# A change to a kernel

A Trainium2 kernel in Tile. Each change is traced through the code before it is run; then its result is given, and at the end why.

## The inputs

From the reference program:

~~~python
D_MODEL = 1024
BATCH = 1
SEQ = 512
DEPTH = 1
MIX_WIDTH = 512
FOX_HEAD_DIM = 64
FOX_HEADS = MIX_WIDTH // FOX_HEAD_DIM
FOX_BLOCK = 128
HGRN_KEY_DIM = 64
HGRN_HEADS = MIX_WIDTH // HGRN_KEY_DIM
HGRN_VAL_DIM = MIX_WIDTH // HGRN_HEADS
HGRN_CHUNK = 64
RWKV_HEAD_DIM = 64
RWKV_HEADS = MIX_WIDTH // RWKV_HEAD_DIM
RWKV_DECAY_RANK = 64
RWKV_ICLR_RANK = 64
RWKV_VRES_RANK = 32
RWKV_GATE_RANK = 128
RWKV_LN_EPS = 64e-5
N_BRANCH = 3
D_FF = 2816
CONV_WIDTH = 3
NORM_EPS = 1e-6
MASK_VALUE = -1e30
LOG_FLOOR = 1e-30
FOX_SIZES = (MIX_WIDTH, MIX_WIDTH, MIX_WIDTH, FOX_HEADS)
HGRN_SIZES = (MIX_WIDTH, MIX_WIDTH, MIX_WIDTH, MIX_WIDTH)
RWKV_SIZES = (MIX_WIDTH, MIX_WIDTH, MIX_WIDTH, RWKV_DECAY_RANK, RWKV_ICLR_RANK, RWKV_GATE_RANK)
GATE_SIZES = (D_MODEL, D_MODEL, D_MODEL)
GROUP_SIZES = (sum(FOX_SIZES), sum(HGRN_SIZES), sum(RWKV_SIZES), sum(GATE_SIZES))
N_IN = sum(GROUP_SIZES)
kernel_name = 'hybrid_fox_hgrn2_rwkv7_block'
_first_inputs = setup_inputs
~~~

The reference program's inputs, by name, type and shape:

~~~text
x: float32 [1, 512, 1024]
c: float32 [1, 1024]
w_ada: float32 [1, 1024, 6144]
b_ada: float32 [1, 6144]
norm1_g: float32 [1, 1024]
norm2_g: float32 [1, 1024]
w_in: float32 [1, 1024, 8456]
fox_b_f: float32 [1, 8]
fox_q_gain: float32 [1, 64]
fox_k_gain: float32 [1, 64]
hgrn_lb: float32 [1, 512]
hgrn_o_gain: float32 [1, 64]
rwkv_mu: float32 [1, 1792]
rwkv_w0: float32 [1, 512]
rwkv_w2: float32 [1, 64, 512]
rwkv_a0: float32 [1, 512]
rwkv_a2: float32 [1, 64, 512]
rwkv_g2: float32 [1, 128, 512]
rwkv_k_k: float32 [1, 512]
rwkv_k_a: float32 [1, 512]
rwkv_r_k: float32 [1, 8, 64]
rwkv_ln_w: float32 [1, 512]
rwkv_ln_b: float32 [1, 512]
rwkv_vres_down: float32 [0, 1024, 32]
rwkv_vres_mu: float32 [0, 32]
rwkv_v0: float32 [0, 512]
rwkv_v2: float32 [0, 32, 512]
w_branch: float32 [1, 3, 512, 1024]
w_out: float32 [1, 1024, 1024]
w_up: float32 [1, 1024, 5632]
conv_w: float32 [1, 3, 5632]
conv_b: float32 [1, 5632]
w_down: float32 [1, 2816, 1024]
~~~

## The kernel

This version passes the check below. Parts that the changes do not touch are left out, as marked.

~~~python
import math
from contextlib import ExitStack
import concourse.bass as bass
import concourse.tile as tile
from concourse import mybir
from concourse._compat import with_exitstack
F32 = mybir.dt.float32
F32R = mybir.dt.float32r
I32 = mybir.dt.int32
AF = mybir.ActivationFunctionType
ALU = mybir.AluOpType
AX = mybir.AxisListType
PSUM = bass.MemoryType.PSUM
DRAM = bass.MemoryType.DRAM
D, S, W, DFF = 1024, 512, 512, 2816
FOX0, HG0, RW0, GA0 = 0, 1544, 3592, 5384
EXPM = math.exp(-0.5)
CONST_COLS = [("ident", 128), ("sel", 128), ("gmask0", 128), ("gmask1", 128), ("tri", 128), ("bones", 128),
              ("hind", 2), ("half16", 2), ("half32", 2), ("id64", 64), ("sel8", 8), ("i16", 256), ("causal", 512)]
CONST_OFF, _o = {}, 0
for _n, _w in CONST_COLS:
    CONST_OFF[_n] = (_o, _o + _w)
    _o += _w
NCONST = _o
EARLY = 256
LEVELS = (1, 2, 4, 8, 16, 32)
ROWS = [("b_ada", 48), ("norm1_g", 8), ("norm2_g", 8), ("rwkv_mu", 14), ("rwkv_w0", 4), ("rwkv_a0", 4),
        ("rwkv_k_k", 4), ("rwkv_k_a", 4), ("rwkv_r_k", 4), ("rwkv_ln_w", 4), ("rwkv_ln_b", 4),
        ("hgrn_lb", 4), ("c", 8), ("fox_q_gain", 1), ("fox_k_gain", 1), ("hgrn_o_gain", 1), ("fox_b_f", 1)]
ROW_OFF, _o = {}, 0
for _n, _w in ROWS:
    ROW_OFF[_n] = _o
    _o += _w
NROWS = _o
@with_exitstack
def block_kernel(ctx: ExitStack, tc: tile.TileContext, I, out, dbg=None, upto=99):
    nc = tc.nc
    sync, v, s, g, pe = nc.sync, nc.vector, nc.scalar, nc.gpsimd, nc.tensor
    P = 128
    cp = ctx.enter_context(tc.tile_pool(name="c", bufs=1))
    hp = ctx.enter_context(tc.tile_pool(name="h", bufs=1))
    wp = ctx.enter_context(tc.tile_pool(name="w", bufs=3))
    bp = ctx.enter_context(tc.tile_pool(name="b", bufs=1))
    dp = ctx.enter_context(tc.tile_pool(name="d", bufs=1, space=DRAM))
    psm = ctx.enter_context(tc.tile_pool(name="psm", bufs=3, space=PSUM))
    psb = ctx.enter_context(tc.tile_pool(name="psb", bufs=5, space=PSUM))
    NP2 = 62
    WB = (3, 6, 6)
    LO_POOL = 3
    ADAB = 4
    LAT = (0.5, 2.5)
    MORDER = (1, 0, 2)
    cnt = [0]
    def nm(n):
        cnt[0] += 1
        return f"{n}_{cnt[0]}"
    def T2(n, shape=(P, 512), dt=F32):
        return bp.tile(list(shape), dt, tag="p2", bufs=NP2, name=nm(n))
    def small(n, shape, bufs=2):
        return bp.tile(list(shape), F32, tag="sm_" + n, bufs=bufs, name=nm(n))
    clk = [0.0]
    def mm(o, lhsT, rhs, start=True, stop=True):
        n = rhs.free_size() if hasattr(rhs, "free_size") else math.prod(rhs.shape[1:])
        if rhs.dtype == F32R:
            clk[0] += n / 2400
        else:
            half = (0.5 if lhsT.shape[0] <= 64 else 1.0) * (0.25 if math.prod(lhsT.shape[1:]) <= 32 else 1.0)
            clk[0] += half * max(0.17, n / 600)
        pe.matmul(o, lhsT=lhsT, rhs=rhs, start=start, stop=stop)
    def transpose(o, i, idn):
        clk[0] += 0.11 if i.shape[0] > 64 else 0.07
        pe.transpose(o, i, idn)
    avail = {}
    def need(*keys):
        for k in keys:
            while k not in avail:
                yield None
        t = max(avail[k][0] for k in keys) - clk[0]
        if t > 0:
            yield t
        return [avail[k][1] for k in keys]
    def post(key, val, lat=0.0):
        avail[key] = (clk[0] + lat, val)
    def run(streams):
        live = [[gen, 0.0, False] for gen in streams]
        while live:
            done = False
            for st in live:
                if st[1] > clk[0] + 1e-9:
                    continue
                c0, n0 = clk[0], len(avail)
                try:
                    lat = next(st[0])
                except StopIteration:
                    live.remove(st)
                    done = True
                    break
                if lat is None and c0 == clk[0] and n0 == len(avail):
                    continue
                lat = lat or 0.0
                st[1] = clk[0] + (lat * LAT[0] + LAT[1] if lat else 0.0)
                done = True
                break
            if not done:
                later = [st[1] for st in live if st[1] > clk[0] + 1e-9]
                assert later, "streams wait for each other"
                clk[0] = min(later)
    def PSM():
        return psm.tile([P, 512], F32, tag="mm", name=nm("mm"))
    def PSB():
        return psb.tile([P, 512], F32, tag="br", name=nm("br"))
    def dump(name, ap_sb, ap_dram):
        if dbg is not None and name in dbg:
            sync.dma_start(ap_dram(dbg[name]), ap_sb)
    def bc(ap, axis, shape):
        return ap.unsqueeze(axis).broadcast_to(list(shape))
    def as3(t, b):
        return t.rearrange("p (a b) -> p a b", b=b)
    con = cp.tile([P, NCONST], F32, name="con")
    lmask = cp.tile([P, 6, 64], I32, name="lmask")
    sync.dma_start(con[:, 0:EARLY], I["consts"][:, 0:EARLY])
    def K(n):
        a, b = CONST_OFF[n]
        return con[:, a:b]
    ident = K("ident")
    rows = cp.tile([P, 128], F32, name="rows")
    g.memset(rows, 0.0)
    for n, w in ROWS:
        o = ROW_OFF[n]
        src = I[n]
        q = sync if n in ("c", "b_ada", "norm1_g") else s
        if n == "fox_b_f":
            q.dma_start(rows[o:o + 1, 0:8], src)
        elif w == 1:
            for hh in range(2):
                q.dma_start(rows[o:o + 1, hh * 64:hh * 64 + 64], src)
        else:
            src = src.rearrange("l (a b) -> (l a) b", b=128) if n != "rwkv_r_k" else src.rearrange(
                "l (a e) d -> (l a) (e d)", e=2)
            q.dma_start(rows[o:o + w, :], src)
    ps0 = PSB()
    pe.transpose(ps0[:, :128], rows, ident)
    cols = cp.tile([P, 128], F32, name="cols")
    v.tensor_copy(cols, ps0[:, :128])
    def C(n, j=0, k=1):
        o = ROW_OFF[n] + j
        return cols[:, o:o + k]
    neghalf = cp.tile([P, 64], F32, name="neghalf")
    g.memset(neghalf, -0.5)
    xt = [[T2("x") for _ in range(2)] for _ in range(4)]
    sig_c = small("sigc", [P, 8])
    s.activation(sig_c, C("c", 0, 8), AF.Sigmoid)
    cs = small("cs", [P, 8])
    v.tensor_tensor(out=cs, in0=sig_c, in1=C("c", 0, 8), op=ALU.mult)
    cb = cp.tile([P, 8, 32], F32, name="cb")
    v.tensor_copy(cb, bc(cs, 2, [P, 8, 32]))
    modc = cp.tile([P, 48], F32, name="modc")
    def ada_load(j):
        raws = []
        for k in range(8):
            raw = wp.tile([P, 512], F32, tag="ada", bufs=ADAB, name=nm("ada"))
            sync.dma_start(raw, I["w_ada"][0, k * P:(k + 1) * P, j * 512:(j + 1) * 512])
            raws.append(raw)
        return raws
    def ada_mm(raws, ps):
        for k in range(8):
            q = k % 4
            mm(ps[32 * q:32 * q + 32, :], cb[:, k, :], raws[k], k < 4, k >= 4)
            yield 0.0
    def ada_cols(j, part):
        ps = PSB()
        for q in range(4):
            mm(ps[:, q:q + 1], part[:, q * P:(q + 1) * P], K("sel")[:, 0:1])
        v.tensor_tensor(out=modc[:, 4 * j:4 * j + 4], in0=ps[:, 0:4], in1=C("b_ada", 4 * j, 4), op=ALU.add)
    def ada_first(j):
        ps = PSB()
        for _ in ada_mm(ada_load(j), ps):
            pass
        part = T2("adap")
        v.tensor_copy(part, ps)
        ada_cols(j, part)
    ada_first(2)
    ada_first(0)
    for tt in range(4):
        for hf in range(2):
            sync.dma_start(xt[tt][hf], I["x"][0, tt * P:(tt + 1) * P, hf * 512:(hf + 1) * 512])
    ada_first(3)
    ada_first(1)
    sync.dma_start(con[:, EARLY:], I["consts"][:, EARLY:])
    sync.dma_start(lmask, I["masks"].rearrange("p (a b) -> p a b", b=64))
    tri = K("tri")
    def rstd_of(ss, n, eps, dst, w):
        g.tensor_scalar(out=dst, in0=ss, scalar1=1.0 / n, scalar2=eps, op0=ALU.mult, op1=ALU.add)
        g.tensor_tensor(out=dst, in0=dst, in1=neghalf[:, :w], op=ALU.pow)
    hhi = hp.tile([P, 8, 512], F32R, tag="hhi", name="hhi")
    hlo = hp.tile([P, 8, 512], F32R, tag="hlo", name="hlo")
    def norm_transposed(xsrc, gname, sc_j, sh_j, hi, lo):
        sc = small("scg", [P, 8])
        v.scalar_tensor_tensor(out=sc, in0=modc[:, sc_j:sc_j + 8], scalar=1.0, in1=C(gname, 0, 8),
                               op0=ALU.add, op1=ALU.mult)
        xn = []
        for tt in range(4):
            ss = small("ss", [P, 2], 4)
            for hf in range(2):
                junk = T2("junk")
                s.activation(junk, xsrc[tt][hf], AF.Square, accum_out=ss[:, hf:hf + 1])
            v.tensor_tensor(out=ss[:, 0:1], in0=ss[:, 0:1], in1=ss[:, 1:2], op=ALU.add)
            r = small("r", [P, 1], 4)
            rstd_of(ss[:, 0:1], D, 1e-6, r, 1)
            pair = []
            for hf in range(2):
                t = T2("xn")
                v.tensor_scalar_mul(t, xsrc[tt][hf], r)
                pair.append(t)
            xn.append(pair)
        for k in range(8):
            ps = PSB()
            for tt in range(4):
                pe.transpose(ps[:, tt * P:(tt + 1) * P], xn[tt][k // 4][:, (k % 4) * P:(k % 4 + 1) * P], ident)
            hf32 = T2("hf")
            s.activation(hf32, ps, AF.Identity, bias=modc[:, sh_j + k:sh_j + k + 1], scale=sc[:, k:k + 1])
            v.tensor_copy(hi[:, k, :], hf32)
            v.tensor_tensor(out=lo[:, k, :], in0=hf32, in1=hi[:, k, :].bitcast(F32), op=ALU.subtract)
    norm_transposed(xt, "norm1_g", 8, 0, hhi, hlo)
    for k in range(8):
        dump("h", hhi[:, k, :].bitcast(F32), lambda d: d[k * P:(k + 1) * P, :])
    nld = [0]
    def split(raw, shape, leng):
        hi = wp.tile(list(shape), F32R, tag="whi", bufs=WB[1], name=nm("whi"))
        lo = wp.tile(list(shape), F32R, tag="wlo", bufs=WB[2], name=nm("wlo"))
        s.activation(hi, raw, AF.Copy)
        (g if leng == "g" else v).tensor_tensor(out=lo, in0=raw, in1=hi.bitcast(F32), op=ALU.subtract)
        return hi, lo
    def load(src, r0, nr, c0, ncol):
        nld[0] += 1
        sh = [P, nr // P, ncol]
        raw = wp.tile(sh, F32, tag="raw", bufs=WB[0], name=nm("raw"))
        sync.dma_start(raw, src[r0:r0 + nr, c0:c0 + ncol].rearrange("(k p) n -> p k n", p=P))
        return split(raw, sh, "g" if nld[0] % LO_POOL == 0 else "v")
    def load8(src, c0):
        out_ = []
        for hf in range(2):
            hi, lo = load(src, hf * 512, 512, c0, P)
            out_ += [(hi[:, k, :], lo[:, k, :]) for k in range(4)]
        return out_
    def mm3(ps, lh, ll, rh, rl, first, last):
        mm(ps, lh, rh, first, False)
        mm(ps, lh, rl, False, False)
        mm(ps, ll, rh, False, last)
    w_in = I["w_in"][0]
    HS = [slice(0, 64), slice(64, 128)]
    def chunk_tokens(src, dst):
        ps = PSB()
        for tt in range(4):
            transpose(ps[:, tt * P:(tt + 1) * P], src[:, tt * P:(tt + 1) * P], ident)
        for par in range(2):
            pv = ps[HS[par]].rearrange("p (c e b) -> p c e b", e=2, b=64)
            for hh in range(2):
                for d in dst:
                    s.activation(d(hh, par), pv[:, :, hh, :], AF.Copy)
    def head_rstd(pss, n, eps, dst):
        v.tensor_scalar(out=dst, in0=pss, scalar1=1.0 / n, scalar2=eps, op0=ALU.mult, op1=ALU.add)
        g.tensor_tensor(out=dst, in0=dst, in1=neghalf[:, :dst.shape[-1]], op=ALU.pow)
    def head_spread(rn):
        rnx = T2("rnx")
        v.tensor_copy(as3(rnx, 64), bc(rn, 2, [P, 8, 64]))
        return rnx
    def head_bcast(rnx):
        psr = PSB()
        for tt in range(4):
            transpose(psr[:, tt * P:(tt + 1) * P], rnx[:, tt * P:(tt + 1) * P], ident)
        return psr
    def head_ss(sq):
        pss = PSB()
        for tt in range(4):
            mm(pss[:, 2 * tt:2 * tt + 2], sq[:, tt * P:(tt + 1) * P], K("hind"))
        return pss[:, 0:8]
    lbm = small("lbm", [P, 4])
    lbe = small("lbe", [P, 4])
    lbr = small("lbr", [P, 4])
    lb = small("lb", [P, 4])
    omlb = small("omlb", [P, 4])
    v.tensor_tensor(out=lbm, in0=C("hgrn_lb", 0, 4), in1=C("hgrn_lb", 0, 4), op=ALU.subtract)
    s.activation(lbe, lbm, AF.Exp)
    v.reciprocal(lbr, lbe)
    v.tensor_tensor(out=lbr, in0=lbr, in1=lbe, op=ALU.mult)
    v.tensor_tensor(out=lb, in0=lbr, in1=lbr, op=ALU.subtract)
    v.tensor_scalar(out=omlb, in0=lb, scalar1=-1.0, scalar2=1.0, op0=ALU.mult, op1=ALU.add)
    def split_y(y):
        hi, lo = T2("yhi", dt=F32R), T2("ylo", dt=F32R)
        s.activation(hi, y, AF.Copy)
        g.tensor_tensor(out=lo, in0=y, in1=hi.bitcast(F32), op=ALU.subtract)
        return hi, lo
    def hgrn(gi):
        sig, q = yield from need(("hf", gi), ("hq", gi))
        gate = T2("gate")
        v.tensor_scalar(out=gate, in0=sig, scalar1=omlb[:, gi:gi + 1], scalar2=lb[:, gi:gi + 1],
# ... lines 298 to 306 left out
        for c in range(8):
            mm(psd[0:64, 2 * c:2 * c + 2], pr[:, c * 64:(c + 1) * 64], K("hind"))
        dg = small("dg", [P, 8])
        pdv = psd[0:64, 0:16].rearrange("p (c e) -> p c e", e=2)
        for hh in range(2):
# ... lines 312 to 335 left out
        V = T2("V", [P, 8, 64])
        kt = T2("ktok", [P, 8, 64])
        for src, dst in ((vi, V), (kb, kt)):
# ... lines 339 to 341 left out
        ps = PSB()
# ... lines 343 to 351 left out
        ps = PSB()
# ... lines 353 to 361 left out
        ss = small("oss", [P, 8])
# ... lines 363 to 369 left out
        ps = PSB()
# ... lines 371 to 391 left out
                v.scalar_tensor_tensor(out=t, in0=ps, scalar=C("hgrn_o_gain"), in1=sg, op0=ALU.mult, op1=ALU.mult)
        post((n, gi), t, 1.5)
    ncum = dp.tile([2, 8, 512], F32, name="ncum")
    qg8 = small("qg8", [P, 1], 1)
    v.tensor_scalar(out=qg8, in0=C("fox_q_gain"), scalar1=0.125, scalar2=0.0, op0=ALU.mult, op1=ALU.add)
# ... lines 397 to 400 left out
        ps = PSB()
        for ip, part in enumerate((hhi, hlo)):
# ... lines 403 to 409 left out
        ps = PSB()
        mm(ps[0:8, :], K("sel8"), fp)
        z = T2("z", [8, 512])
        v.tensor_scalar(out=z, in0=ps[0:8, :], scalar1=C("fox_b_f")[0:8, :], scalar2=0.0, op0=ALU.add, op1=ALU.add)
# ... lines 414 to 417 left out
        s.activation(nz, nz, AF.Ln, bias=1.0)
# ... lines 419 to 428 left out
    def fox_evac(n, gi, ps):
        raw = T2(n)
        s.activation(raw, ps, AF.Copy)
        post((n, gi), raw, 1.0)
    def fox(gi):
        rn = small("qkr", [P, 2, 8])
        raws = yield from need(("fq", gi), ("fk", gi))
# ... lines 436 to 442 left out
        QK = []
# ... lines 444 to 461 left out
        ps = PSB()
        for tt in range(4):
            transpose(ps[:, tt * P:(tt + 1) * P], vc[:, tt * P:(tt + 1) * P], ident)
        V = T2("fv")
# ... lines 466 to 468 left out
        for tt in range(4):
            n = (tt + 1) * P
            PTs, Ls = [], []
            for hh in range(2):
                QT, KT = QK[hh], QK[2 + hh]
                ps = PSB()
                mm(ps[:, :n], QT[:, tt * P:(tt + 1) * P], KT[:, :n])
                L = T2("L")
# ... lines 477 to 494 left out
            for hh in range(2):
# ... lines 496 to 498 left out
                PT = T2("PT")
# ... lines 500 to 520 left out
    ones64 = cp.tile([P, 64], F32, name="ones64")
# ... lines 522 to 525 left out
    v.tensor_scalar(out=omka, in0=C("rwkv_k_a", 0, 4), scalar1=-1.0, scalar2=1.0, op0=ALU.mult, op1=ALU.add)
    def rwkv_evac(n, j, ps):
        t = T2(n)
        s.activation(t, ps, AF.Identity, scale=omu[:, j:j + 1], bias=0.0)
        v.scalar_tensor_tensor(out=t[:, 1:], in0=ps[:, :511], scalar=C("rwkv_mu", j), in1=t[:, 1:],
                               op0=ALU.mult, op1=ALU.add)
        lat = 1.8
        if n == "rwa":
            s.activation(t[0:64, :], t[0:64, :], AF.Tanh)
            lat = 2.5
        if n == "rg":
            s.activation(t, t, AF.Sigmoid)
            lat = 2.5
        post((n, j % 4 if j < 12 else 0), t, lat)
    def f2(ap):
        return ap.rearrange("p a b -> p (a b)")
    def dview(t, off, dims):
        flat = t if len(t.shape) == 1 else t.rearrange("a b -> (a b)")
        base = flat[0:1]
        return bass.AP(base.tensor, base.offset + off, dims)
    def rwkv_a(gi):
# ... lines 547 to 553 left out
        s.activation(a, psa, AF.Sigmoid, bias=C("rwkv_a0", gi))
# ... lines 555 to 557 left out
        s.activation(sg, psw, AF.Sigmoid, bias=C("rwkv_w0", gi))
        sq = T2("ksq")
        s.activation(sq, kx, AF.Square, scale=C("rwkv_k_k", gi))
# ... lines 561 to 576 left out
        s.activation(wx, sg, AF.Exp, scale=-EXPM)
        wi = T2("wi")
        s.activation(wi, cum, AF.Exp, scale=EXPM)
        s.activation(cum, cum, AF.Exp, scale=-EXPM)
# ... lines 581 to 588 left out
        AR, BK = [], []
        for hf in range(2):
# ... lines 591 to 601 left out
        rk = T2("rk")
        v.scalar_tensor_tensor(out=rk, in0=rx, scalar=C("rwkv_r_k", gi), in1=kx, op0=ALU.mult, op1=ALU.mult)
        yield 3.0
        G, BT = [[None, None], [None, None]], []
        Ld = T2("Ld", [P, 8, 64])
        for hf in range(2):
# ... lines 608 to 616 left out
        d1 = dp.tile([8 * 8320], F32, tag="d1", bufs=2, name=nm("d1"))
        for hh in range(2):
# ... lines 619 to 622 left out
        XZ = T2("XZ", [64, 2, 16, 16])
        X = XZ[:, 0, :, :]
# ... lines 625 to 631 left out
        for hh in range(2):
# ... lines 633 to 648 left out
        d2 = dp.tile([2, 8 * 2048], F32, tag="d2", bufs=2, name=nm("d2"))
# ... lines 650 to 653 left out
        UV = [T2("UV", [P, 4, 2, 64]) for _ in range(2)]
        MV = [T2("MV", [P, 4, 2, 64]) for _ in range(2)]
# ... lines 656 to 658 left out
        Q = [slice(32 * q, 32 * q + 32) for q in range(4)]
# ... lines 660 to 664 left out
        ps = PSB()
# ... lines 666 to 671 left out
        ps = PSB()
# ... lines 673 to 683 left out
        ps = PSB()
# ... lines 685 to 688 left out
        for hh in range(2):
            s.activation(Y32[Q[2 * hh + 1]], ps[Q[2 * hh + 1], 0:256].rearrange("p (c j) -> p c j", j=32), AF.Copy)
        yield 0.8
        ps = PSB()
# ... lines 693 to 695 left out
        for hh in range(2):
# ... lines 697 to 702 left out
    def rwkv_b(gi):
# ... lines 704 to 767 left out
        ps = PSB()
        for c in range(8):
            for hh in range(2):
                mm(ps[HS[hh], c * 64:(c + 1) * 64], xc[HS[hh], c, :], ident[HS[hh], HS[hh]])
        psg = PSB()
        mm(psg, g2[:, gs], sgl)
        y = T2("yr")
        s.activation(y, ps, AF.Identity, scale=C("rwkv_ln_w", gi), bias=C("rwkv_ln_b", gi))
        yield 0.7
        v.tensor_tensor(out=y, in0=y, in1=bv, op=ALU.add)
        v.tensor_tensor(out=y, in0=y, in1=psg, op=ALU.mult)
        yield 1.2
        dump("yr", y, lambda d: d[gi * P:(gi + 1) * P, :])
        post(("y", 2, gi), y, 0.0)
    gt1 = [T2("gt1") for _ in range(2)]
    gt2 = [T2("gt2") for _ in range(2)]
    mg = []
    def proj(c0, evac, *arg, after=None):
        def compute(w):
            ps = PSM()
            for k in range(8):
                mm3(ps, w[k][0], w[k][1], hhi[:, k, :], hlo[:, k, :], k == 0, k == 7)
                yield 0.0
            evac(*arg, ps)
        return lambda: load8(w_in, c0), compute, after
    def gate_evac(key, ps):
        t = T2("gt")
        s.activation(t, ps, AF.Sigmoid)
        post(key, t)
    def ysplit(i):
        def compute(_):
            for k in range(4):
                y, = yield from need(("y", i, k))
                hi, lo = T2("yhi", dt=F32R), T2("ylo", dt=F32R)
                s.activation(hi, y, AF.Copy)
                (g if k % 2 else v).tensor_tensor(out=lo, in0=y, in1=hi.bitcast(F32), op=ALU.subtract)
                post(("ys", i, k), (hi, lo))
        return lambda: None, compute, [("y", i, k) for k in range(4)]
    def merge(i, mt, first):
        def compute(w):
            whi, wlo = w
            y = []
            for k in range(4):
                y += yield from need(("ys", i, k))
            ps = PSM()
            for k in range(4):
                mm3(ps, whi[:, k, :], wlo[:, k, :], y[k][0], y[k][1], k == 0, k == 3)
                yield 0.0
            gt, = yield from need(("gate", i, mt))
            if first:
                mg.append(T2("mg"))
                v.tensor_tensor(out=mg[mt], in0=ps, in1=gt, op=ALU.mult)
            else:
                v.tensor_tensor(out=gt, in0=ps, in1=gt, op=ALU.mult)
                g.tensor_tensor(out=mg[mt], in0=mg[mt], in1=gt, op=ALU.add)
        return lambda: load(I["w_branch"][0, i], 0, 512, mt * P, P), compute, [("y", i, k) for k in range(4)] + [("gate", i, mt)]
    ones = cp.tile([P, P], F32, name="ones")
    g.memset(ones, 1.0)
    def ada_stream():
        yield 60.0
        for j in (6, 7, 8, 9, 4, 5, 10, 11):
            raws = ada_load(j)
            acc = T2("adac")
            yield 3.0
            for k in range(8):
                if k == 0:
                    v.tensor_scalar(out=acc, in0=raws[k], scalar1=cs[:, 0:1], scalar2=0.0, op0=ALU.mult, op1=ALU.add)
                else:
                    v.scalar_tensor_tensor(out=acc, in0=raws[k], scalar=cs[:, k:k + 1], in1=acc, op0=ALU.mult, op1=ALU.add)
                yield 3.0
            ps = PSB()
            if 6 <= j < 10:
                for q in range(4):
                    mm(ps[:, q:q + 1], acc[:, q * P:(q + 1) * P], ones[:, 0:1])
                v.tensor_tensor(out=modc[:, 4 * j:4 * j + 4], in0=ps[:, 0:4], in1=C("b_ada", 4 * j, 4), op=ALU.add)
            else:
                bb = T2("bb")
                sync.dma_start(bb, I["b_ada"][0:1, j * 512:(j + 1) * 512].partition_broadcast(P)[:, 0, :])
                mm(ps, ones, acc)
                dst = (gt1 if j < 6 else gt2)[j % 2]
                v.tensor_tensor(out=dst, in0=ps, in1=bb, op=ALU.add)
            yield 3.0
    def big(jobs):
        def pick():
            for i, job in enumerate(jobs):
                if all(k in avail for k in job[2]):
                    del jobs[i]
                    return job, job[0]()
            return None
        nxt = None
        while jobs or nxt:
            if nxt is None:
                nxt = pick()
            if nxt is None:
                yield None
                continue
            cur, nxt = nxt, pick()
            yield from cur[0][1](cur[1])
            yield 0.0
    jobs = [proj(RW0 + 12 * P, rwkv_evac, "rwa", 12, after=[])]
    for gi in range(4):
        def gate(n):
            return [(n, gi - 1)] if gi else []
        for n, j in (("rk", 4 + gi), ("rr", gi), ("rv", 8 + gi)):
            jobs.append(proj(RW0 + j * P, rwkv_evac, n, j, after=gate("rwkv_a")))
        for n, o in (("hf", 512), ("hq", 0), ("hi", 1024), ("hg", 1536)):
            jobs.append(proj(HG0 + o + gi * P, hgrn_evac, n, gi, after=gate("hgrn")))
        if gi == 0:
            jobs.append(proj(RW0 + 13 * P, rwkv_evac, "rg", 13, after=[]))
        for n, o in (("fq", 0), ("fk", 512), ("fv", 1024)):
            jobs.append(proj(FOX0 + o + gi * P, fox_evac, n, gi, after=gate("fox")))
    first, late = True, [("fox", 3)]
    for i in MORDER:
        jobs.append(ysplit(i))
        jobs += [proj(GA0 + i * D + mt * P, gate_evac, ("gate", i, mt), after=late) for mt in range(8)]
        late = late + [("y", i, k) for k in range(4)]
        jobs += [merge(i, mt, first) for mt in range(8)]
        first = False
    def each(f):
        for gi in range(4):
            post((f.__name__, gi), None)
            yield from f(gi)
    def foxes():
        yield from fox_decay()
        yield from each(fox)
    run([each(rwkv_b), each(rwkv_a), each(hgrn), foxes(), ada_stream(), big(jobs)])
    for k in range(8):
        dump("mg", mg[k], lambda d: d[k * P:(k + 1) * P, :])
    mhi = hp.tile([P, 8, 512], F32R, tag="hhi", name="mhi")
    mlo = hp.tile([P, 8, 512], F32R, tag="hlo", name="mlo")
    for k in range(8):
        s.activation(mhi[:, k, :], mg[k], AF.Copy)
        v.tensor_tensor(out=mlo[:, k, :], in0=mg[k], in1=mhi[:, k, :].bitcast(F32), op=ALU.subtract)
    wo = []
    for k in range(8):
        for q in range(2):
            raw = wp.tile([P, 512], F32, tag="raw", bufs=WB[0], name=nm("wo"))
            sync.dma_start(raw, I["w_out"][0, k * P:(k + 1) * P, q * 512:(q + 1) * 512])
            hi, lo = T2("wohi", dt=F32R), T2("wolo", dt=F32R)
            s.activation(hi, raw, AF.Copy)
            (g if q else v).tensor_tensor(out=lo, in0=raw, in1=hi.bitcast(F32), op=ALU.subtract)
            wo.append((hi, lo))
    x1 = [[T2("x1") for _ in range(2)] for _ in range(4)]
    for tt in range(4):
        for hf in range(2):
            sync.dma_start(x1[tt][hf], I["x"][0, tt * P:(tt + 1) * P, hf * 512:(hf + 1) * 512])
    for tt in range(4):
        tsl = slice(tt * P, (tt + 1) * P)
        for q in range(2):
            ps = PSM()
            for k in range(8):
                mm3(ps, mhi[:, k, tsl], mlo[:, k, tsl], wo[2 * k + q][0], wo[2 * k + q][1], k == 0, k == 7)
            t = T2("t1")
            v.tensor_tensor(out=t, in0=ps, in1=gt1[q], op=ALU.mult)
            xs = x1[tt][q]
            g.tensor_tensor(out=xs, in0=xs, in1=t, op=ALU.add)
    for tt in range(4):
        for q in range(2):
            dump("x1", x1[tt][q], lambda d: d[tt * P:(tt + 1) * P, q * 512:(q + 1) * 512])
    h2hi = hp.tile([P, 8, 512], F32R, tag="hhi", name="h2hi")
    h2lo = hp.tile([P, 8, 512], F32R, tag="hlo", name="h2lo")
    norm_transposed(x1, "norm2_g", 32, 24, h2hi, h2lo)
    cw_rows = T2("cw_rows", [44, 4, 128])
    s.dma_start(cw_rows[:, 0:3, :], I["conv_w"][0].rearrange("w (j p) -> j w p", p=P))
    s.dma_start(cw_rows[:, 3, :], I["conv_b"][0].rearrange("(j p) -> j p", p=P))
    cw = cp.tile([P, 4, 44], F32, name="cw")
    ps = PSB()
    for i in range(4):
        pe.transpose(ps[:, i * 44:(i + 1) * 44], cw_rows[:, i, :], ident[0:44, 0:44])
    v.tensor_copy(cw, as3(ps[:, 0:176], 44))
    w_up = I["w_up"][0]
    ACT = []
    for j in range(22):
        us = []
        for part in range(2):
            jj = part * 22 + j
            w = load8(w_up, jj * P)
            ps = PSM()
            for k in range(8):
                mm3(ps, w[k][0], w[k][1], h2hi[:, k, :], h2lo[:, k, :], k == 0, k == 7)
            u = T2("u")
            s.activation(u, ps, AF.Identity, scale=cw[:, 2, jj:jj + 1], bias=cw[:, 3, jj:jj + 1])
            v.scalar_tensor_tensor(out=u[:, 1:], in0=ps[:, :511], scalar=cw[:, 1, jj:jj + 1], in1=u[:, 1:], op0=ALU.mult, op1=ALU.add)
            v.scalar_tensor_tensor(out=u[:, 2:], in0=ps[:, :510], scalar=cw[:, 0, jj:jj + 1], in1=u[:, 2:], op0=ALU.mult, op1=ALU.add)
            us.append(u)
        sg = T2("sg")
        s.activation(sg, us[1], AF.Sigmoid)
        v.tensor_tensor(out=us[1], in0=us[1], in1=sg, op=ALU.mult)
        v.tensor_tensor(out=us[0], in0=us[0], in1=us[1], op=ALU.mult)
        ahi, alo = T2("ahi", dt=F32R), T2("alo", dt=F32R)
        s.activation(ahi, us[0], AF.Copy)
        v.tensor_tensor(out=alo, in0=us[0], in1=ahi.bitcast(F32), op=ALU.subtract)
        ACT.append((ahi, alo))
    acc = [PSM() for _ in range(3)] + [PSB() for _ in range(5)]
    w_down = I["w_down"][0]
    for k in range(22):
        for q in range(2):
            whi, wlo = load(w_down, k * P, P, q * 512, 512)
            for tt in range(4):
                tsl = slice(tt * P, (tt + 1) * P)
                mm3(acc[tt * 2 + q], ACT[k][0][:, tsl], ACT[k][1][:, tsl], whi[:, 0, :], wlo[:, 0, :], k == 0, k == 21)
    for tt in range(4):
        for q in range(2):
            t = T2("t2")
            v.tensor_tensor(out=t, in0=acc[tt * 2 + q], in1=gt2[q], op=ALU.mult)
            xs = x1[tt][q]
            v.tensor_tensor(out=t, in0=xs, in1=t, op=ALU.add)
            sync.dma_start(out[0, tt * P:(tt + 1) * P, q * 512:(q + 1) * 512], t)
def _constants(np):
    i = np.arange(128)
    c = {}
    c["ident"] = np.eye(128)
    sel = np.zeros((128, 128))
    sel[::32, :] = 1
    c["sel"] = sel
    sp, tp = i[:, None] % 64, i[None, :] % 64
    rho = i[None, :] >= 64
    m = np.where(rho, sp <= tp, sp < tp).astype(np.float64)
    off = (i[:, None] % 64) // 16 != (i[None, :] % 64) // 16
    for hh in range(2):
        own = (i[:, None] // 64 == hh) & (i[None, :] < 64)
        c[f"gmask{hh}"] = np.where(own & ~off, 0.0, m)
    c["half16"] = (i[:, None] % 32) // 16 == np.arange(2)[None, :]
    c["half32"] = (i[:, None] % 64) // 32 == np.arange(2)[None, :]
    c["tri"] = i[:, None] <= i[None, :]
    c["bones"] = (i[:, None] // 64) == (i[None, :] // 64)
    c["hind"] = (i[:, None] // 64) == np.arange(2)[None, :]
    c["id64"] = (i[:, None] % 64) == np.arange(64)[None, :]
    c["sel8"] = (i[:, None] % 32) == np.arange(8)[None, :]
    c["i16"] = np.broadcast_to(np.eye(16).reshape(1, 256), (128, 256))
    c["causal"] = np.concatenate([np.zeros((128, 384)), np.where(i[None, :] > i[:, None], -1e30, 0.0)], axis=1)
    con = np.concatenate([np.asarray(c[n], np.float32).reshape(128, w) for n, w in CONST_COLS], axis=1)
    masks = []
    s_, t_ = i[:, None] % 64, np.arange(64)[None, :]
    for mm in LEVELS:
        masks.append((s_ // (2 * mm) == t_ // (2 * mm)) & (t_ % (2 * mm) >= mm) & (s_ % (2 * mm) < mm))
    return np.ascontiguousarray(con), np.ascontiguousarray(np.concatenate(masks, axis=1).astype(np.int32))
_INS = ['x', 'c', 'w_ada', 'b_ada', 'norm1_g', 'norm2_g', 'w_in', 'fox_b_f', 'fox_q_gain', 'fox_k_gain',
        'hgrn_lb', 'hgrn_o_gain', 'rwkv_mu', 'rwkv_w0', 'rwkv_w2', 'rwkv_a0', 'rwkv_a2', 'rwkv_g2',
        'rwkv_k_k', 'rwkv_k_a', 'rwkv_r_k', 'rwkv_ln_w', 'rwkv_ln_b', 'w_branch', 'w_out', 'w_up',
        'conv_w', 'conv_b', 'w_down']
def kernel(**inputs):
# ... lines 1010 to 1013 left out
    from concourse.bass_utils import run_bass_kernel_spmd as _run
    nc = _bacc.Bacc("TRN2", target_bir_lowering=False, num_devices=1)
    arrays, aps = {}, {}
    feeds = {n: _np.ascontiguousarray(inputs[n]) for n in _INS}
    feeds["consts"], feeds["masks"] = _constants(_np)
    for name, a in feeds.items():
        arrays[f"in_{name}_dram"] = a
        aps[name] = nc.dram_tensor(f"in_{name}_dram", a.shape, _mybir.dt.from_np(a.dtype), kind="ExternalInput").ap()
    out = nc.dram_tensor("out_0_dram", (1, S, D), F32, kind="ExternalOutput").ap()
    with _tile.TileContext(nc) as tc:
        block_kernel(tc, aps, out)
    r = _run(nc, [arrays], core_ids=[0])
    return r.results[0]["out_0_dram"]
~~~

## The check

Each version is built for the chip and then run in the instruction-level simulator with its race detector on. The run must end, and the outputs must be finite and agree with the reference within bounds. A version can fail by a data race, a semaphore race, a deadlock, NaN or inf, wrong values, a read of memory that it has not written, or a refusal by the build. The simulator fills memory that was never written with NaN and refuses most reads of bytes that still belong to an earlier tile. Tile gives a tile its slot at its first write; tiles of one tag take their slots in the order in which the code first writes them, while other ready work may be reordered; a deadlock over slots is found when the kernel is built.

## Change 1, to the kernel above

~~~diff
--- before.py
+++ after.py
@@ -15,23 +15,23 @@
 D, S, W, DFF = 1024, 512, 512, 2816
 FOX0, HG0, RW0, GA0 = 0, 1544, 3592, 5384
 EXPM = math.exp(-0.5)
-CONST_COLS = [("ident", 128), ("sel", 128), ("gmask0", 128), ("gmask1", 128), ("tri", 128), ("bones", 128),
+CONST_COLS = [("ident", 128), ("gmask0", 128), ("gmask1", 128), ("bones", 128),
               ("hind", 2), ("half16", 2), ("half32", 2), ("id64", 64), ("sel8", 8), ("i16", 256), ("causal", 512)]
 CONST_OFF, _o = {}, 0
 for _n, _w in CONST_COLS:
     CONST_OFF[_n] = (_o, _o + _w)
     _o += _w
 NCONST = _o
-EARLY = 256
 LEVELS = (1, 2, 4, 8, 16, 32)
 ROWS = [("b_ada", 48), ("norm1_g", 8), ("norm2_g", 8), ("rwkv_mu", 14), ("rwkv_w0", 4), ("rwkv_a0", 4),
         ("rwkv_k_k", 4), ("rwkv_k_a", 4), ("rwkv_r_k", 4), ("rwkv_ln_w", 4), ("rwkv_ln_b", 4),
-        ("hgrn_lb", 4), ("c", 8), ("fox_q_gain", 1), ("fox_k_gain", 1), ("hgrn_o_gain", 1), ("fox_b_f", 1)]
+        ("hgrn_lb", 4), ("fox_q_gain", 1), ("fox_k_gain", 1), ("hgrn_o_gain", 1), ("fox_b_f", 1)]
 ROW_OFF, _o = {}, 0
 for _n, _w in ROWS:
     ROW_OFF[_n] = _o
     _o += _w
 NROWS = _o
+NFIRST = 56
 @with_exitstack
 def block_kernel(ctx: ExitStack, tc: tile.TileContext, I, out, dbg=None, upto=99):
     nc = tc.nc
@@ -118,112 +118,117 @@
         return t.rearrange("p (a b) -> p a b", b=b)
     con = cp.tile([P, NCONST], F32, name="con")
     lmask = cp.tile([P, 6, 64], I32, name="lmask")
-    sync.dma_start(con[:, 0:EARLY], I["consts"][:, 0:EARLY])
+    crow = cp.tile([8, P], F32, name="crow")
+    sync.dma_start(crow, I["c"].rearrange("l (a b) -> (l a) b", b=P))
+    sync.dma_start(con[:, 0:P], I["consts"][:, 0:P])
     def K(n):
         a, b = CONST_OFF[n]
         return con[:, a:b]
     ident = K("ident")
-    rows = cp.tile([P, 128], F32, name="rows")
-    g.memset(rows, 0.0)
-    for n, w in ROWS:
-        o = ROW_OFF[n]
-        src = I[n]
-        q = sync if n in ("c", "b_ada", "norm1_g") else s
-        if n == "fox_b_f":
-            q.dma_start(rows[o:o + 1, 0:8], src)
-        elif w == 1:
-            for hh in range(2):
-                q.dma_start(rows[o:o + 1, hh * 64:hh * 64 + 64], src)
-        else:
-            src = src.rearrange("l (a b) -> (l a) b", b=128) if n != "rwkv_r_k" else src.rearrange(
-                "l (a e) d -> (l a) (e d)", e=2)
-            q.dma_start(rows[o:o + w, :], src)
-    ps0 = PSB()
-    pe.transpose(ps0[:, :128], rows, ident)
-    cols = cp.tile([P, 128], F32, name="cols")
-    v.tensor_copy(cols, ps0[:, :128])
+    neghalf = cp.tile([P, 64], F32, name="neghalf")
+    g.memset(neghalf, -0.5)
+    ones = cp.tile([P, P], F32, name="ones")
+    g.memset(ones, 1.0)
+    cols = cp.tile([P, NROWS], F32, name="cols")
     def C(n, j=0, k=1):
         o = ROW_OFF[n] + j
         return cols[:, o:o + k]
-    neghalf = cp.tile([P, 64], F32, name="neghalf")
-    g.memset(neghalf, -0.5)
-    xt = [[T2("x") for _ in range(2)] for _ in range(4)]
-    sig_c = small("sigc", [P, 8])
-    s.activation(sig_c, C("c", 0, 8), AF.Sigmoid)
-    cs = small("cs", [P, 8])
-    v.tensor_tensor(out=cs, in0=sig_c, in1=C("c", 0, 8), op=ALU.mult)
-    cb = cp.tile([P, 8, 32], F32, name="cb")
-    v.tensor_copy(cb, bc(cs, 2, [P, 8, 32]))
+    def load_rows(names, first):
+        rows = T2("rows", [P, P])
+        if not first:
+            g.memset(rows, 0.0)
+        base = 0 if first else NFIRST
+        for n, w in names:
+            o = ROW_OFF[n] - base
+            src = I[n]
+            if n == "fox_b_f":
+                sync.dma_start(rows[o:o + 1, 0:8], src)
+            elif w == 1:
+                for hh in range(2):
+                    sync.dma_start(rows[o:o + 1, hh * 64:hh * 64 + 64], src)
+            else:
+                src = src.rearrange("l (a b) -> (l a) b", b=128) if n != "rwkv_r_k" else src.rearrange(
+                    "l (a e) d -> (l a) (e d)", e=2)
+                sync.dma_start(rows[o:o + w, :], src)
+        return rows
+    def put_rows(rows, first):
+        a, b = (0, NFIRST) if first else (NFIRST, NROWS)
+        ps = PSB()
+        pe.transpose(ps[:, 0:b - a], rows[0:b - a, :], ident[0:b - a, 0:b - a])
+        v.tensor_copy(cols[:, a:b], ps[:, 0:b - a])
     modc = cp.tile([P, 48], F32, name="modc")
-    def ada_load(j):
+    def ada_load(j, start=False):
         raws = []
         for k in range(8):
-            raw = wp.tile([P, 512], F32, tag="ada", bufs=ADAB, name=nm("ada"))
+            raw = T2("ada") if start else wp.tile([P, 512], F32, tag="ada", bufs=ADAB, name=nm("ada"))
             sync.dma_start(raw, I["w_ada"][0, k * P:(k + 1) * P, j * 512:(j + 1) * 512])
             raws.append(raw)
         return raws
-    def ada_mm(raws, ps):
-        for k in range(8):
-            q = k % 4
-            mm(ps[32 * q:32 * q + 32, :], cb[:, k, :], raws[k], k < 4, k >= 4)
-            yield 0.0
-    def ada_cols(j, part):
-        ps = PSB()
-        for q in range(4):
-            mm(ps[:, q:q + 1], part[:, q * P:(q + 1) * P], K("sel")[:, 0:1])
-        v.tensor_tensor(out=modc[:, 4 * j:4 * j + 4], in0=ps[:, 0:4], in1=C("b_ada", 4 * j, 4), op=ALU.add)
-    def ada_first(j):
-        ps = PSB()
-        for _ in ada_mm(ada_load(j), ps):
-            pass
-        part = T2("adap")
-        v.tensor_copy(part, ps)
-        ada_cols(j, part)
-    ada_first(2)
-    ada_first(0)
+    ada_raw = {2: ada_load(2, True)}
+    rows0 = load_rows(ROWS[:2], True)
+    ada_raw[0] = ada_load(0, True)
+    xt = [[T2("x") for _ in range(2)] for _ in range(4)]
     for tt in range(4):
         for hf in range(2):
             sync.dma_start(xt[tt][hf], I["x"][0, tt * P:(tt + 1) * P, hf * 512:(hf + 1) * 512])
-    ada_first(3)
-    ada_first(1)
-    sync.dma_start(con[:, EARLY:], I["consts"][:, EARLY:])
-    sync.dma_start(lmask, I["masks"].rearrange("p (a b) -> p a b", b=64))
-    tri = K("tri")
+    ps0 = PSB()
+    pe.transpose(ps0[:, 0:8], crow, ident[0:8, 0:8])
+    ccol = small("ccol", [P, 8], 1)
+    v.tensor_copy(ccol, ps0[:, 0:8])
+    cs = small("cs", [P, 8], 1)
+    s.activation(cs, ccol, AF.Sigmoid)
+    v.tensor_tensor(out=cs, in0=cs, in1=ccol, op=ALU.mult)
+    cb = cp.tile([P, 8, 32], F32, name="cb")
+    v.tensor_copy(cb, bc(cs, 2, [P, 8, 32]))
+    sel = cp.tile([P, 1], F32, name="sel")
+    v.tensor_reduce(out=sel, in_=ident.rearrange("p (a b) -> p a b", b=32)[:, :, 0], axis=AX.X, op=ALU.add)
+    def ada_put(j, ps):
+        v.tensor_tensor(out=modc[:, 4 * j:4 * j + 4], in0=ps[:, 0:4], in1=C("b_ada", 4 * j, 4), op=ALU.add)
+    def ada_first(j):
+        ps = PSM()
+        for k in range(8):
+            q = k % 4
+            mm(ps[32 * q:32 * q + 32, :], cb[:, k, :], ada_raw[j][k], k < 4, k >= 4)
+        part = T2("adap")
+        v.tensor_copy(part, ps)
+        ps = PSM()
+        for q in range(4):
+            mm(ps[:, q:q + 1], part[:, q * P:(q + 1) * P], sel)
+        ada_put(j, ps)
     def rstd_of(ss, n, eps, dst, w):
         g.tensor_scalar(out=dst, in0=ss, scalar1=1.0 / n, scalar2=eps, op0=ALU.mult, op1=ALU.add)
         g.tensor_tensor(out=dst, in0=dst, in1=neghalf[:, :w], op=ALU.pow)
     hhi = hp.tile([P, 8, 512], F32R, tag="hhi", name="hhi")
     hlo = hp.tile([P, 8, 512], F32R, tag="hlo", name="hlo")
-    def norm_transposed(xsrc, gname, sc_j, sh_j, hi, lo):
-        sc = small("scg", [P, 8])
-        v.scalar_tensor_tensor(out=sc, in0=modc[:, sc_j:sc_j + 8], scalar=1.0, in1=C(gname, 0, 8),
-                               op0=ALU.add, op1=ALU.mult)
-        xn = []
-        for tt in range(4):
-            ss = small("ss", [P, 2], 4)
-            for hf in range(2):
-                junk = T2("junk")
-                s.activation(junk, xsrc[tt][hf], AF.Square, accum_out=ss[:, hf:hf + 1])
-            v.tensor_tensor(out=ss[:, 0:1], in0=ss[:, 0:1], in1=ss[:, 1:2], op=ALU.add)
-            r = small("r", [P, 1], 4)
-            rstd_of(ss[:, 0:1], D, 1e-6, r, 1)
-            pair = []
-            for hf in range(2):
-                t = T2("xn")
-                v.tensor_scalar_mul(t, xsrc[tt][hf], r)
-                pair.append(t)
-            xn.append(pair)
-        for k in range(8):
-            ps = PSB()
-            for tt in range(4):
-                pe.transpose(ps[:, tt * P:(tt + 1) * P], xn[tt][k // 4][:, (k % 4) * P:(k % 4 + 1) * P], ident)
-            hf32 = T2("hf")
-            s.activation(hf32, ps, AF.Identity, bias=modc[:, sh_j + k:sh_j + k + 1], scale=sc[:, k:k + 1])
-            v.tensor_copy(hi[:, k, :], hf32)
-            v.tensor_tensor(out=lo[:, k, :], in0=hf32, in1=hi[:, k, :].bitcast(F32), op=ALU.subtract)
-    norm_transposed(xt, "norm1_g", 8, 0, hhi, hlo)
-    for k in range(8):
-        dump("h", hhi[:, k, :].bitcast(F32), lambda d: d[k * P:(k + 1) * P, :])
+    def normed(xs):
+        ss = small("ss", [P, 2], 4)
+        for hf in range(2):
+            junk = T2("junk")
+            s.activation(junk, xs[hf], AF.Square, accum_out=ss[:, hf:hf + 1])
+        v.tensor_tensor(out=ss[:, 0:1], in0=ss[:, 0:1], in1=ss[:, 1:2], op=ALU.add)
+        r = small("r", [P, 1], 4)
+        rstd_of(ss[:, 0:1], D, 1e-6, r, 1)
+        pair = []
+        for hf in range(2):
+            t = T2("xn")
+            v.tensor_scalar_mul(t, xs[hf], r)
+            pair.append(t)
+        return pair
+    def modulation(sc, gname, sc_j, ks):
+        v.scalar_tensor_tensor(out=sc[:, ks], in0=modc[:, sc_j + ks.start:sc_j + ks.stop], scalar=1.0,
+                               in1=C(gname, ks.start, ks.stop - ks.start), op0=ALU.add, op1=ALU.mult)
+    def turned(xn, tts, k):
+        ps = PSB()
+        for i, tt in enumerate(tts):
+            pe.transpose(ps[:, i * P:(i + 1) * P], xn[tt][k // 4][:, (k % 4) * P:(k % 4 + 1) * P], ident)
+        return ps
+    def modulated(ps, tts, k, sc, sh_j, hi, lo):
+        n = len(tts) * P
+        tsl = slice(tts[0] * P, tts[0] * P + n)
+        hf32 = T2("hf")
+        s.activation(hf32[:, :n], ps[:, :n], AF.Identity, bias=modc[:, sh_j + k:sh_j + k + 1], scale=sc[:, k:k + 1])
+        v.tensor_copy(hi[:, k, tsl], hf32[:, :n])
+        v.tensor_tensor(out=lo[:, k, tsl], in0=hf32[:, :n], in1=hi[:, k, tsl].bitcast(F32), op=ALU.subtract)
     nld = [0]
     def split(raw, shape, leng):
         hi = wp.tile(list(shape), F32R, tag="whi", bufs=WB[1], name=nm("whi"))
@@ -237,17 +242,48 @@
         raw = wp.tile(sh, F32, tag="raw", bufs=WB[0], name=nm("raw"))
         sync.dma_start(raw, src[r0:r0 + nr, c0:c0 + ncol].rearrange("(k p) n -> p k n", p=P))
         return split(raw, sh, "g" if nld[0] % LO_POOL == 0 else "v")
+    def load4(src, c0, hf):
+        hi, lo = load(src, hf * 512, 512, c0, P)
+        return [(hi[:, k, :], lo[:, k, :]) for k in range(4)]
     def load8(src, c0):
-        out_ = []
-        for hf in range(2):
-            hi, lo = load(src, hf * 512, 512, c0, P)
-            out_ += [(hi[:, k, :], lo[:, k, :]) for k in range(4)]
-        return out_
+        return load4(src, c0, 0) + load4(src, c0, 1)
     def mm3(ps, lh, ll, rh, rl, first, last):
         mm(ps, lh, rh, first, False)
         mm(ps, lh, rl, False, False)
         mm(ps, ll, rh, False, last)
     w_in = I["w_in"][0]
+    ALLT = list(range(4))
+    first_tiles = [RW0 + 12 * P, RW0 + 4 * P, RW0]
+    put_rows(rows0, True)
+    ada_first(2)
+    ada_raw[3] = ada_load(3, True)
+    ada_first(0)
+    xn = [normed(xt[tt]) for tt in range(4)]
+    tps = [turned(xn, ALLT, k) for k in range(4)]
+    sc1 = small("sc1", [P, 8], 1)
+    modulation(sc1, "norm1_g", 8, slice(0, 4))
+    for k in range(4):
+        modulated(tps[k], ALLT, k, sc1, 0, hhi, hlo)
+    fw = [load4(w_in, c0, 0) for c0 in first_tiles]
+    ada_raw[1] = ada_load(1, True)
+    sync.dma_start(con[:, P:], I["consts"][:, P:])
+    rows1 = load_rows(ROWS[2:], False)
+    fps = []
+    ada_first(3)
+    tps = [turned(xn, ALLT, k) for k in range(4, 8)]
+    ada_first(1)
+    modulation(sc1, "norm1_g", 8, slice(4, 8))
+    for k in range(4, 8):
+        modulated(tps[k - 4], ALLT, k, sc1, 0, hhi, hlo)
+    for i in range(3):
+        fps.append(PSM())
+        for k in range(4):
+            mm3(fps[i], fw[i][k][0], fw[i][k][1], hhi[:, k, :], hlo[:, k, :], k == 0, False)
+        fw[i] += load4(w_in, first_tiles[i], 1)
+    put_rows(rows1, False)
+    sync.dma_start(lmask, I["masks"].rearrange("p (a b) -> p a b", b=64))
+    for k in range(8):
+        dump("h", hhi[:, k, :].bitcast(F32), lambda d: d[k * P:(k + 1) * P, :])
     HS = [slice(0, 64), slice(64, 128)]
     def chunk_tokens(src, dst):
         ps = PSB()
@@ -821,8 +857,6 @@
                 v.tensor_tensor(out=gt, in0=ps, in1=gt, op=ALU.mult)
                 g.tensor_tensor(out=mg[mt], in0=mg[mt], in1=gt, op=ALU.add)
         return lambda: load(I["w_branch"][0, i], 0, 512, mt * P, P), compute, [("y", i, k) for k in range(4)] + [("gate", i, mt)]
-    ones = cp.tile([P, P], F32, name="ones")
-    g.memset(ones, 1.0)
     def ada_stream():
         yield 60.0
         for j in (6, 7, 8, 9, 4, 5, 10, 11):
@@ -864,11 +898,19 @@
             cur, nxt = nxt, pick()
             yield from cur[0][1](cur[1])
             yield 0.0
-    jobs = [proj(RW0 + 12 * P, rwkv_evac, "rwa", 12, after=[])]
+    def proj_rest(i, n, j):
+        def compute(_):
+            for k in range(4):
+                w = fw[i][4 + k]
+                mm3(fps[i], w[0], w[1], hhi[:, 4 + k, :], hlo[:, 4 + k, :], False, k == 3)
+                yield 0.0
+            rwkv_evac(n, j, fps[i])
+        return lambda: None, compute, []
+    jobs = [proj_rest(0, "rwa", 12), proj_rest(1, "rk", 4), proj_rest(2, "rr", 0)]
     for gi in range(4):
         def gate(n):
             return [(n, gi - 1)] if gi else []
-        for n, j in (("rk", 4 + gi), ("rr", gi), ("rv", 8 + gi)):
+        for n, j in (("rk", 4 + gi), ("rr", gi), ("rv", 8 + gi))[0 if gi else 2:]:
             jobs.append(proj(RW0 + j * P, rwkv_evac, n, j, after=gate("rwkv_a")))
         for n, o in (("hf", 512), ("hq", 0), ("hi", 1024), ("hg", 1536)):
             jobs.append(proj(HG0 + o + gi * P, hgrn_evac, n, gi, after=gate("hgrn")))
@@ -926,7 +968,11 @@
             dump("x1", x1[tt][q], lambda d: d[tt * P:(tt + 1) * P, q * 512:(q + 1) * 512])
     h2hi = hp.tile([P, 8, 512], F32R, tag="hhi", name="h2hi")
     h2lo = hp.tile([P, 8, 512], F32R, tag="hlo", name="h2lo")
-    norm_transposed(x1, "norm2_g", 32, 24, h2hi, h2lo)
+    xn = [normed(x1[tt]) for tt in range(4)]
+    sc2 = small("sc2", [P, 8], 1)
+    modulation(sc2, "norm2_g", 32, slice(0, 8))
+    for k in range(8):
+        modulated(turned(xn, ALLT, k), ALLT, k, sc2, 24, h2hi, h2lo)
     cw_rows = T2("cw_rows", [44, 4, 128])
     s.dma_start(cw_rows[:, 0:3, :], I["conv_w"][0].rearrange("w (j p) -> j w p", p=P))
     s.dma_start(cw_rows[:, 3, :], I["conv_b"][0].rearrange("(j p) -> j p", p=P))
@@ -977,9 +1023,6 @@
     i = np.arange(128)
     c = {}
     c["ident"] = np.eye(128)
-    sel = np.zeros((128, 128))
-    sel[::32, :] = 1
-    c["sel"] = sel
     sp, tp = i[:, None] % 64, i[None, :] % 64
     rho = i[None, :] >= 64
     m = np.where(rho, sp <= tp, sp < tp).astype(np.float64)
@@ -989,7 +1032,6 @@
         c[f"gmask{hh}"] = np.where(own & ~off, 0.0, m)
     c["half16"] = (i[:, None] % 32) // 16 == np.arange(2)[None, :]
     c["half32"] = (i[:, None] % 64) // 32 == np.arange(2)[None, :]
-    c["tri"] = i[:, None] <= i[None, :]
     c["bones"] = (i[:, None] // 64) == (i[None, :] // 64)
     c["hind"] = (i[:, None] // 64) == np.arange(2)[None, :]
     c["id64"] = (i[:, None] % 64) == np.arange(64)[None, :]
~~~

### Trace

1. Hunks in diff order:
 - Module constants: `sel` and `tri` leave `CONST_COLS`, `EARLY` goes, `c` leaves `ROWS`, `NFIRST = 56` is added.
 - Prologue: `crow`, `ones`, `sel`, `load_rows`/`put_rows`; `cols` shrinks to `NROWS`. The startup `ada` tiles move to tag `p2`, and `ada_first` moves to PSM.
 - Norm: `norm_transposed` is split into `normed`, `modulation`, `turned`, `modulated`.
 - Loads: `load4`, then the straight-line start with `fw` and `fps` (three PSM banks).
 - `ones` moves up from the merge area.
 - Jobs: three `proj_rest` jobs replace `rwa`, `rk` 0 and `rr` 0.
 - Norm 2 uses the new helpers, with `sc2`.
 - `_constants` loses two entries.

2. Do the constant offsets still match? `ident` is first, columns 0 to 128, so `con[:, 0:P]` fills exactly `ident` and `con[:, P:]` fills the rest. `_constants` concatenates by `CONST_COLS`, so the host and kernel layouts move together. The printed users of `K` are `ident`, `sel8`, `hind`; the last two run after `con[:, P:]`. A use of `tri` could only be in left-out lines and is not guessed at. No printed line reads `EARLY` any more.

3. Row table: 48 + 8 = 56, which is `NFIRST`. Then norm2_g 8, mu 14, seven entries of 4 (28), hgrn_lb 4, four singles: 58, so `NROWS` is 114. The first `rows` has no memset; is row 55 written in full? `b_ada` fills rows 0 to 47 with 128 columns and `norm1_g` rows 48 to 55. `rows[0:b - a, :]` reads only those 56, so no unwritten byte is read. The second has `g.memset(rows, 0.0)` before its DMAs; `fox_b_f` sits at row 113 - 56 = 57, columns 0:8, and the others there are zero. Its transpose reads rows 0:58 against `ident[0:58, 0:58]` into 58 columns, copied to `cols[:, 56:114]`. Shapes close.

4. Who writes each `C(...)` before its first read? `ada_put` needs `b_ada` and `modulation` needs `norm1_g`; both follow `put_rows(rows0, True)`. The printed readers of later names (`hgrn_lb`, `fox_q_gain`, `rwkv_k_a`) follow `put_rows(rows1, False)`. Closed by code order.

5. `c` path: `crow` [8,128] is transposed by `ident[0:8, 0:8]` into `ps0[:, 0:8]`, copied to `ccol`, sigmoid into `cs`, multiplied by `ccol` into `cs`. That is silu, in the same layout as before. `cs` has one buffer and lives until `ada_stream`; no other printed `small("cs")` exists, so nothing waits for its slot.

6. Is `sel` the same vector? `ident` viewed as 4 by 32 and taken at b = 0 gives columns 0, 32, 64, 96. Their sum is 1 at partitions 0, 32, 64, 96 and 0 elsewhere, which is the old column `sel[::32, :] = 1`. The operand is fp32 in SBUF, reduced along the free axis on VectorE, which the Trainium skill's VectorE page names as the axis the engine can reduce. The final matmul is 128 by 1 as before.

7. `ada_first` accumulation: k = 0..3 start quadrants 0..3, k = 4..7 add to them. The Trainium skill's PSUM page has `first_mm` clear a bank by quadrants written, so k = 1 starting quadrant 1 leaves quadrant 0's partial intact. The four later `[P,1]` outputs each start in the same bank, but none accumulates further, so cleared bits lose nothing.

8. Modulation indices. j = 2 gives `modc` 8:12 and j = 0 gives 0:4; the first `modulation` reads 8:12 with gain 0:4, and `modulated` k = 0..3 reads shifts 0..3 and `sc1` 0..3. j = 3 gives 12:16 and j = 1 gives 4:8; the second reads 12:16 with gain 4:8, and k = 4..7 uses `tps[k - 4]`, built by `range(4, 8)`. Middle trip k = 5: `tps[1]`, shift column 5, `xn[tt][1][:, 128:256]`. Right. With ALLT, n = 512 and `tsl` is 0:512, so all of `hhi` and `hlo` is written before `fps` reads it.

9. Tag `p2`, 62 slots, in first-write order: ada 2 (8), rows (9), ada 0 (17), xt (25), adap (26), ada 3 (34), adap (35), four times two junk and two xn (51), four hf (55), ada 1 (63). Can the 63rd wait for ever? The first `ada` tile was last read in `ada_first(2)`, whose inputs all have slots already. Later tiles take slots whose readers are earlier in the code. `xn` stays until the second `turned`, which needs PSB only. No cycle.

10. PSB, 5 slots: ps0, rows, then `turned` 0..2 fill them; the fourth takes ps0's after `v.tensor_copy(ccol, ...)`. The second group of four needs the first group's `modulated` reads, which depend on `ada_first(2)` and `ada_first(0)`, both earlier on PE. `put_rows(rows1)` needs one freed by the second `modulated` group. Closed.

11. PSM, 3 slots: `fps` holds all three across the start of `run`. Does another PSM tile come before an evacuation? All `ada_first` calls precede them. In `jobs`, `proj_rest` 0, 1, 2 come first; `pick` prefetches only loads, never `PSM()`. Tile four is made in `proj` for `rv`, after `rwkv_evac` has read `fps[0]`. Printed PSM users in the streams are only `proj` and `merge`; left-out lines are not judged.

12. Weight slots, `whi`/`wlo` 6 each: three first halves, then three second halves, six in all. The first three are released by their `fps` matmuls, already issued without waiting on later slots. While `proj_rest(2)` runs, the `rv` prefetch takes two of the three freed ones. `raw` has 3, each freed by `split`. No circular wait.

13. Split accumulation: the first half uses start `k == 0` with last False, the rest start False and stop at `k == 3`. `fw[i]` has four pairs, then four more, so `fw[i][4 + k]` pairs with `hhi[:, 4 + k, :]`. Each group owns its bank, so no foreign `first_mm` reaches it.

14. Job mapping: `first_tiles` is tiles 12, 4, 0; jobs are rwa 12, rk 4, rr 0. The slice `[0 if gi else 2:]` leaves only `rv` for gi = 0. Posted keys are ("rwa",0), ("rk",0), ("rr",0). `pick` returns a tuple even when the load is None, so the job is not lost; `job[2]` is an empty list.

15. Norm 2: `modulation` reads 32:40 and shifts 24 + k, columns filled by j = 6..9 in `ada_stream`. The arithmetic is unchanged. `ones` is set earlier by memset, before its reader. SBUF shrinks: `con` loses 1024 bytes per partition, `rows` 512.

16. Weighing: no fault follows from the printed lines. The riskiest new access is `fps` kept open in every PSM slot into `run`; the line `jobs = [proj_rest(0, "rwa", 12), ...` puts its evacuations before any new `PSM()`. The residue is left-out uses of `tri` or PSM. A pass is expected.

Verdict before the run: it passes the check (chance of passing: 88 in 100).

### Result

The version passed the check.

## Why change 1 passed

A near version read memory that it had not written, or went out of bounds:

~~~text
RuntimeError: Attempt to read data for sbuf tensor cols_84 (id: 11) accessed memory that's uninitialized
~~~

From that version to this one:

~~~diff
--- before.py
+++ after.py
@@ -255,7 +255,7 @@
     ALLT = list(range(4))
     first_tiles = [RW0 + 12 * P, RW0 + 4 * P, RW0]
+    put_rows(rows0, True)
     ada_first(2)
     ada_raw[3] = ada_load(3, True)
-    put_rows(rows0, True)
     ada_first(0)
     xn = [normed(xt[tt]) for tt in range(4)]
~~~

The tightest place is the first read of `cols`. Before the change, `cols` was filled by one transpose and copy ahead of every reader. Now `put_rows` fills it in two parts, and `ada_put` reads `C("b_ada", 4 * j, 4)` as soon as `ada_first(2)` runs. The line that keeps it right is `put_rows(rows0, True)` directly before `ada_first(2)`: it copies columns 0 to 55, that is `b_ada` and `norm1_g`, so the read of columns 8 to 11 finds written bytes.

In the near version that call stood after `ada_first(2)` and `ada_raw[3] = ada_load(3, True)`. Tile takes dependencies from the code's order, so a read coded before the write has no writer to wait for. The message names `cols_84` as uninitialized; the reader is likely the `ada_put` of `ada_first(2)`, since it is the only `cols` access ahead of the moved call. The message does not name the instruction.

The rule, that for most reads a tile must be written in code order before it is read, comes from the check's statement and the message, with Tile taking dependencies from the code's order. The remaining columns, 56 to 113, are written by `put_rows(rows1, False)` ahead of their printed readers. Behaviour on a chip: not run.

The trace in hindsight. Step 4 decided it: it asked who writes each `C(...)` and closed on `put_rows(rows0, True)` standing before `ada_put`, the very line that the near version moved. One sentence of step 10 is false: `put_rows(rows1, False)` makes the eleventh PSB tile, which needs six of the earlier ten released, and `ps0`, the first `put_rows` tile and the four tiles of the first `turned` group are six; so its slot is freed by the first `modulated` group, not by the second. The step's conclusion stands. Recounted: 48 + 8 = 56; 8 + 14 + 28 + 4 + 4 = 58, hence 114; the `p2` count of 63 through the last tile of `ada` 1; five PSB slots and three PSM slots. Steps 2 and 11 left uses of `tri` and of PSM in unprinted lines open; the pass settles both for the build and the simulator. The pass likewise shows that the slots of steps 9 to 12 do not deadlock.

To carry over. When one fill of a constant tile is split into parts and its readers are moved earlier, check for each column range that the part's write precedes, in code order, the first reader, including readers inside helper functions.
